# A change to a kernel

A Trainium2 kernel in Tile. Each change is traced through the code before it is run; then its result is given, and at the end why.

## The inputs

From the reference program:

~~~python
D_MODEL = 1024
BATCH = 1
SEQ = 1024
DEPTH = 1
BRANCH_WIDTH = D_MODEL
N_BRANCHES = 3
CHUNK = 128
GMLP_GROUPS = 8
GMLP_GROUP_DIM = BRANCH_WIDTH // GMLP_GROUPS
CONV_WIDTH = 31
XATTN_HEADS = 4
XATTN_HEAD_DIM = BRANCH_WIDTH // XATTN_HEADS
MEM_LEN = 256
OFF_A_U = 0
OFF_A_V = OFF_A_U + BRANCH_WIDTH
OFF_A_G = OFF_A_V + BRANCH_WIDTH
OFF_B_A = OFF_A_G + BRANCH_WIDTH
OFF_B_B = OFF_B_A + BRANCH_WIDTH
OFF_B_G = OFF_B_B + BRANCH_WIDTH
OFF_C_Q = OFF_B_G + BRANCH_WIDTH
OFF_C_G = OFF_C_Q + BRANCH_WIDTH
OFF_MERGE = OFF_C_G + BRANCH_WIDTH
N_IN = OFF_MERGE + N_BRANCHES * D_MODEL
RMS_EPS = 1e-6
LN_EPS = 1e-5
kernel_name = "hybrid_gmlp_conformer_xattn_gated_merge"
_first_inputs = setup_inputs
_narrow_inputs = setup_inputs
~~~

The reference program's inputs, by name, type and shape:

~~~text
x: float32 [1, 1024, 1024]
mem: float32 [1, 256, 1024]
norm_g: float32 [1, 1024]
mem_norm_g: float32 [1, 1024]
w_in: float32 [1, 1024, 11264]
gmlp_ln_g: float32 [1, 1024]
gmlp_ln_b: float32 [1, 1024]
w_s: float32 [1, 8, 128, 128]
b_s: float32 [1, 8, 128]
conv_w: float32 [1, 31, 1024]
conv_b: float32 [1, 1024]
conv_ln_g: float32 [1, 1024]
conv_ln_b: float32 [1, 1024]
w_kv: float32 [1, 1024, 2048]
w_branch: float32 [1, 3, 1024, 1024]
w_out: float32 [1, 1024, 1024]
final_norm_g: float32 [1024]
~~~

## The kernel

This version passes the check below. Parts that the changes do not touch are left out, as marked.

~~~python
from contextlib import ExitStack
import concourse.bass as bass
import concourse.tile as tile
from concourse import mybir
from concourse.masks import make_identity
from concourse._compat import with_exitstack
F32 = mybir.dt.float32
F32R = mybir.dt.float32r
AF = mybir.ActivationFunctionType
ALU = mybir.AluOpType
AX = mybir.AxisListType
PSUM = bass.MemoryType.PSUM
DRAM = bass.MemoryType.DRAM
P = 128
D = 1024
S = 1024
KT = D // P
TT = S // P
H = 512
M = 256
MT = M // P
# ... lines 22 to 25 left out
RMS_EPS = 1e-6
LN_EPS = 1e-5
BLK_U, BLK_V, BLK_GA, BLK_BA, BLK_BB, BLK_GB, BLK_Q, BLK_GC, BLK_M0 = range(9)
(COL_NORM, COL_MEMN, COL_CLG, COL_CLB, COL_CB, COL_LNG, COL_LNB) = range(0, 56, 8)
# ... lines 30 to 36 stand in the diff
    wpool = ctx.enter_context(tc.tile_pool(name="wpool", bufs=2))
    slots = ctx.enter_context(tc.tile_pool(name="slots", bufs=NSLOT))
    small = ctx.enter_context(tc.tile_pool(name="small", bufs=2))
    dram = ctx.enter_context(tc.tile_pool(name="dram", bufs=1, space=DRAM))
    ps1 = ExitStack()
    bank1 = ps1.enter_context(tc.tile_pool(name="bank1", bufs=8, space=PSUM))
    uid = [0]
    def nm(s):
        uid[0] += 1
        return f"{s}_{uid[0]}"
    def slot(dt=F32, shape=(P, 1024), s="s"):
        return slots.tile(list(shape), dt, tag="slot", name=nm(s))
    def op(shape=(P, 2, H), s="op"):
        return wpool.tile(list(shape), F32R, tag="op", name=nm(s), bufs=NOP)
    def half(s="u"):
        return wpool.tile([P, H], F32, tag="half", name=nm(s), bufs=NHALF)
    def bank(s="b"):
        return bank1.tile([P, H], F32, tag="b", name=nm(s))
    def f(ap):
        return ap.bitcast(F32)
    def split(src, hi, lo):
        A.copy(hi, src)
        V.tensor_tensor(lo, src, f(hi), ALU.subtract)
    def keep(ins):
        tc.keep_in_program_order(ins)
    def raw_load(src, pin=False):
        raw = wpool.tile([P, 1024], F32, tag="raw", name=nm("raw"), bufs=NRAW)
        ins = nc.sync.dma_start(out=raw, in_=src)
        if pin:
            keep(ins)
        return raw
    def wchunk(src, raw=None):
        hi, lo = op((P, 1024), "whi"), op((P, 1024), "wlo")
        split(raw_load(src) if raw is None else raw, hi, lo)
        return hi, lo
    def flat(ps):
        return ps.rearrange("p a b -> p (a b)")
    def rsqrt(a, w):
        s = small.tile([P, w], F32, tag=f"rs_s{w}", name=nm("rs_s"))
        y = small.tile([P, w], F32, tag=f"rs_y{w}", name=nm("rs_y"))
        t = small.tile([P, w], F32, tag=f"rs_t{w}", name=nm("rs_t"))
        A.activation(out=s, in_=a, func=AF.Sqrt)
        V.reciprocal(out=y, in_=s)
        V.tensor_tensor(t, y, y, ALU.mult)
        V.tensor_tensor(t, t, a, ALU.mult)
# ... lines 82 to 102 stand in the diff
        else:
            sq = slot(shape=(P, w), s="sq")
            A.activation(out=sq, in_=src, func=AF.Square)
            V.tensor_tensor(acc_tile, acc_tile, sq, ALU.add)
    def store(dst, src):
        G.dma_start(out=dst, in_=src)
    def load(src, dt=F32, shape=(P, 1024), s="ld", eng=None):
        t = slot(dt, shape, s)
        (eng or (nc.sync if dt == F32 else G)).dma_start(out=t, in_=src)
        return t
    def spill(s, dt=F32, shape=(P, S)):
# ... lines 114 to 159 stand in the diff
    def k_out(e, ps):
        hd, e2 = divmod(e, 2)
        if e2 == 0:
            kks[hd] = slot(F32R, (P, 2, 2, M), "k")
        kk = kks[hd]
        tmp = half("kt")
        V.tensor_tensor(tmp[:, :M], ps[:, :M], mrb, ALU.mult)
        split(tmp[:, :M], kk[:, 0, e2, :], kk[:, 1, e2, :])
        if e2 == 1:
            store(kdram[hd], f(kks.pop(hd)))
    late = []
    xg = [None] * KT
    def x_gain(k):
        v = xr[k][:, :H]
        xg[k] = slot(F32R, (P, 2, H), "xg")
# ... lines 175 to 208 stand in the diff
        V.scalar_tensor_tensor(out=v, in0=v, scalar=c1(COL_NORM, k), in1=rb[:, c * H:(c + 1) * H],
                               op0=ALU.mult, op1=ALU.mult)
# ... lines 211 to 230 stand in the diff
                    k = 2 * c + kk2
                    ws = slice(kk2 * H, (kk2 + 1) * H)
# ... lines 233 to 239 stand in the diff
            tmp = half("vt")
            A.activation(out=tmp, in_=pst[m], func=AF.Copy, scale=mr[:, m:m + 1])
            for hh in range(2):
                hs = slice(hh * HD, (hh + 1) * HD)
                split(tmp[:, hs], vv[hh][:, 0, m, :], vv[hh][:, 1, m, :])
        for hh in range(2):
            store(vdram[hf * 2 + hh], f(vv[hh]))
    T1, T2, T3, T4 = [], [], [], []
    def combine(k):
        b11, b12 = xr[k][:, :H], xr[k][:, H:]
        b21, b22 = xr[k + 4][:, :H], xr[k + 4][:, H:]
        t1, t2 = half("t1"), half("t2")
        for lst, o, x0, x1 in ((T1, t1, b12, b11), (T2, t2, b22, t1), (T3, b12, b22, b12), (T4, b21, b21, t2)):
            V.tensor_tensor(o, x0, x1, ALU.subtract)
            q = slot(F32R, (P, 2, H), "T")
            split(o, q[:, 0, :], q[:, 1, :])
            lst.append(q)
    nx = 0
    vadram = spill("vad", shape=(TT, P, D))
    for th in range(2):
        va = [slot(s="va") for _ in range(4)]
        for ch in range(2):
            pst = [bank() for _ in range(4)]
            for c in range(4):
                hi, lo = wchunk(None, raw_load(wv[ch * 4 + c], True))
                for t in range(4):
                    ts_ = slice(t * P, (t + 1) * P)
                    for kk2 in range(2):
                        k = 2 * c + kk2
                        q = B[k // 4][1][k % 4] if th else xg[k]
                        ws = slice(kk2 * H, (kk2 + 1) * H)
                        for j, (a, w) in enumerate(((0, hi), (1, hi), (0, lo))):
                            T.matmul(pst[t], q[:, a, ts_], w[:, ws], start=(k == 0 and j == 0),
                                     stop=(k == KT - 1 and j == 2))
# ... lines 274 to 284 stand in the diff
                elif i % 2 == 0:
                    x_norm(i // 2, 0)
                    x_norm(i // 2 + 4, 0)
                else:
                    combine(i // 2)
            for t in range(4):
                A.activation(out=va[t][:, ch * H:(ch + 1) * H], in_=pst[t], func=AF.Gelu_apprx_tanh,
                             scale=1.0 if th else xrs[:, t:t + 1])
        mv = small.tile([P, 4, 2], F32, tag="mv", name=nm("mv"))
        for t in range(4):
            st = small.tile([P, 2, 6], F32, tag="st", name=nm("st"))
            for hf in range(2):
                V.bn_stats(out=st[:, hf, :], in_=va[t][:, hf * H:(hf + 1) * H])
            V.bn_aggr(out=mv[:, t, :], in_=st)
        va_a = small.tile([P, 4], F32, tag="vaa", name=nm("va_a"))
        V.tensor_scalar(va_a, mv[:, :, 1], LN_EPS, None, ALU.add)
        vr = rsqrt(va_a, 4)
        vm = small.tile([P, 4], F32, tag="vam", name=nm("va_m"))
        V.scalar_tensor_tensor(out=vm, in0=mv[:, :, 0], scalar=-1.0, in1=vr, op0=ALU.mult, op1=ALU.mult)
        for t in range(4):
            A.activation(out=va[t], in_=va[t], func=AF.Identity, scale=vr[:, t:t + 1], bias=vm[:, t:t + 1])
            store(vadram[th * 4 + t], va[t])
    pend = []
    def prod(ps, w, m, start, stop):
        for k in range(4):
            ks = slice(k * P, (k + 1) * P)
            for j, (a, b) in enumerate(((0, 0), (0, 1), (1, 0))):
                T.matmul(ps, w[:, a, ks], m[k][:, b, :], start=(start and k == 0 and j == 0),
                         stop=(stop and k == 3 and j == 2), skip_group_check=not start)
    def operand(src):
        o = op()
        split(src, o[:, 0, :], o[:, 1, :])
        return o
    def pair(blk, p, consume):
        r0, r1 = raw_load(wf[blk, 2 * p]), raw_load(wf[blk, 2 * p + 1])
        a11, a12, a21, a22 = r0[:, :H], r0[:, H:], r1[:, :H], r1[:, H:]
        s1, s2, s3, s4 = [wpool.tile([P, H], F32, tag="sum", name=nm("sum"), bufs=NSUM) for _ in range(4)]
        V.tensor_tensor(s1, a21, a22, ALU.add)
        V.tensor_tensor(s2, s1, a11, ALU.subtract)
        o11 = operand(a11)
        x, z = bank("x"), bank("z")
        prod(x, o11, B[0][0], True, True)
        p1 = half("p1")
        A.copy(p1, x)
        if pend:
            pend.pop(0)()
        o12 = operand(a12)
        V.tensor_tensor(s3, a11, a21, ALU.subtract)
        V.tensor_tensor(s4, a12, s2, ALU.subtract)
        prod(z, o12, B[1][0], True, True)
        ca, cb = slot(s="ca"), slot(s="cb")
        V.tensor_tensor(ca[:, :H], z, p1, ALU.add)
        if pend:
            pend.pop(0)()
        os2 = operand(s2)
        prod(x, os2, T2, False, True)
        u2 = half("u2")
        A.copy(u2, x)
        os1 = operand(s1)
        y = bank("y")
        prod(y, os1, T1, True, True)
        os3 = operand(s3)
        prod(x, os3, T3, False, True)
        u3 = half("u3")
        A.copy(u3, x)
        V.tensor_tensor(cb[:, H:], y, u3, ALU.add)
        o22 = operand(a22)
        os4 = operand(s4)
        def fin1():
            prod(x, o22, T4, False, True)
        def fin2():
            prod(y, os4, B[1][1], False, True)
            V.tensor_tensor(ca[:, H:], y, u2, ALU.add)
            consume(ca, cb, x)
        pend.extend((fin1, fin2))
    def apply(func):
        def go(ca, cb, x):
            A.activation(out=ca, in_=ca, func=func)
            A.activation(out=cb[:, :H], in_=x, func=func)
            A.activation(out=cb[:, H:], in_=cb[:, H:], func=func)
        return go
    def finish(ca, cb, x):
        A.copy(cb[:, :H], x)
    def kept(fn, then):
        def go(ca, cb, x):
            fn(ca, cb, x)
            then(ca, cb)
        return go
    todo = []
    def pump(n):
        while n and todo:
            try:
                next(todo[0])
                n -= 1
            except StopIteration:
                todo.pop(0)
    cdram = [spill("cd") for _ in range(KT)]
    csum = slot(s="csum")
# ... lines 383 to 396 left out
    def to_dram(dst):
        def go(p):
            def then(ca, cb):
# ... lines 400 to 407 left out
    held = {}
    def hold(key):
        def then(ca, cb):
            held[key] = (ca, cb)
        return then
    def glu(p):
        def then(ca, cb):
# ... lines 415 to 422 left out
        keep(nc.sync.dma_start(out=ws, in_=wst[:, 2 * p:2 * p + 2, :]))
        keep(nc.sync.dma_start(out=bsb.rearrange("p g t -> p (g t)"),
                               in_=bs[:, 2 * p * P:(2 * p + 2) * P].broadcast_to([P, 2 * P])))
        G.affine_select(out=ws, in_=ws, pattern=[[0, 2], [1, P]], compare_op=ALU.is_ge, fill=0.0, base=0,
                        channel_multiplier=-1)
# ... lines 428 to 430 left out
        ps = bank("ws")[:, :2 * P]
# ... lines 432 to 435 left out
    def hold_u(p):
        def then(ca, cb):
# ... lines 438 to 445 left out
    def ugate(p):
        def then(ca, cb):
# ... lines 448 to 469 left out
    def flush():
        while unstored:
            store(*unstored.pop(0))
    def wsum(w, i, j):
        t = slot(F32R, s="ws")
        for n, b in enumerate((SUMB, SUMO)[w][i]):
            src = (wb1, wo)[w][b + j]
            if n:
                G.dma_start(out=f(t), in_=src, accum_op=ALU.add)
            else:
                nc.sync.dma_start(out=f(t), in_=src)
                flush()
            yield
        hi = slot(F32R, s="wsh")
        split(f(t), hi, t)
        unstored.extend(((sdram[w, i, j][0], f(hi)), (sdram[w, i, j][1], f(t))))
        yield
    sums = [wsum(w, i, j) for w in range(2) for i in SUMB for j in range(2)]
    def spump(n):
        while n and sums:
            try:
                next(sums[0])
                n -= 1
            except StopIteration:
                sums.pop(0)
                if not sums:
                    flush()
    bra = {}
    sig, silu, gelu = apply(AF.Sigmoid), apply(AF.Silu), apply(AF.Gelu_apprx_tanh)
    for p in range(4):
        for i, (blk, fn, then) in enumerate((
            (BLK_BB, sig, hold("b")),
            (BLK_BA, finish, glu(p)),
            (BLK_U, gelu, hold_u(p)),
            (BLK_GA, silu, ugate(p)),
            (BLK_GC, silu, to_dram(sgcdram)(p)),
            (BLK_GB, silu, to_dram(sgbdram)(p)),
            (BLK_Q, finish, to_dram(qdram)(p)),
            (BLK_M0, sig, to_dram(gdram[0])(p)),
            (BLK_M0 + 2, sig, to_dram(gdram[2])(p)),
            (BLK_M0 + 1, sig, to_dram(gdram[1])(p)),
        )):
            if p == 3 and i == 9:
                for e in range(NPRE):
                    bra[e] = load(udram[e], s="bra")
            if i == 2:
                spatial_load(p)
            spump(1)
            pair(blk, p, kept(fn, then))
            if i == 3:
                for g in range(2 * p, 2 * p + NVA):
                    vas[g] = va_load(g)
            pump(PUMP[i])
            spump(SPUMP)
    spump(10 ** 6)
    ready = {}
    order = [(n, d) for n in (0, 2) for d in range(KT)]
    raws = []
    def fetch(upto):
        for i in range(len(raws), min(upto, len(order))):
            raws.append(raw_load(wbr[order[i][0] // 2, order[i][1]], True))
    def weights(n, d):
        i = order.index((n, d))
        fetch(i + 1)
        return wchunk(None, raws[i])
    bhi, blo = [None] * KT, [None] * KT
    def branch_tile(e, val):
        bhi[e] = slot(F32R, s="bhi")
        blo[e] = slot(F32R, s="blo")
        split(val, bhi[e], blo[e])
    kv = {}
    def kv_load(hd):
        kv[hd] = (load(kdram[hd], F32R, (P, 2, 2, M), "k"), load(vdram[hd], F32R, (P, 2, MT, HD), "v"))
    for d in range(NRDY):
        ready[0, d] = weights(0, d)
    pend.pop(0)()
    for e in range(NPRE):
        branch_tile(e, bra[e])
    kv_load(0)
    pend.pop(0)()
    ps1.close()
    psum = ctx.enter_context(tc.tile_pool(name="psum", bufs=4, space=PSUM))
    def acc(shape=(P, 2, H)):
        return psum.tile(list(shape), F32, tag="acc", name=nm("acc"))
    def misc():
        return acc()[:, 0, :]
    def proj(n, d, xhi, xlo, between=None):
        hi, lo = ready.pop((n, d), None) or weights(n, d)
        fetch(order.index((n, d)) + 1 + NFETCH)
        ps = acc()
        for k in range(KT):
            if k == 4 and between:
                between()
            ks = slice(k * P, (k + 1) * P)
            for j, (w, m) in enumerate(((hi, xhi), (hi, xlo), (lo, xhi))):
                for hf in range(2):
                    T.matmul(ps[:, hf, :], w[:, ks], m[k][:, hf * H:(hf + 1) * H],
                             start=(k == 0 and j == 0), stop=(k == KT - 1 and j == 2))
        return flat(ps)
    def merge(n, d, between=None):
        g = load(gdram[n][d], s="gate")
        ps = proj(n, d, bhi, blo, between)
        V.tensor_tensor(g, ps, g, ALU.mult)
# ... lines 573 to 590 left out
    def att_softmax(n):
        q = unit.pop(n)
        kk = kv[n // 2][0]
        ps = acc((P, 4, M))
# ... lines 595 to 600 left out
        V.tensor_reduce(out=nmx, in_=ps, axis=AX.X, op=ALU.max)
# ... lines 602 to 604 left out
        for i in range(4):
            A.activation(out=ex[:, i, :], in_=ps[:, i, :], func=AF.Exp, bias=nmx[:, i:i + 1], scale=1.0 / 16.0,
                         accum_out=sm[:, i:i + 1])
        rc = small.tile([P, 4], F32, tag="rc", name=nm("rc"))
        V.reciprocal(out=rc, in_=sm)
# ... lines 610 to 612 left out
    def att_probs(n):
        ex = unit.pop(n)
        ps = acc((P, MT, H))
# ... lines 616 to 618 left out
        hi = slot(F32R, (P, MT, H), "phi")
        lo = slot(F32R, (P, MT, H), "plo")
# ... lines 621 to 627 left out
        ps = acc()
# ... lines 629 to 640 left out
    def events(i):
        for n, at in enumerate(ATT):
# ... lines 643 to 646 left out
        for n, at in enumerate(ATT):
# ... lines 648 to 651 left out
    for e in range(NPRE, KT):
        branch_tile(e, load(udram[e], s="bra"))
        if e == EQ:
            att_q(0)
    merged = [None] * KT
    for d in range(KT):
        merged[d] = merge(0, d, lambda: events(2 * d))
# ... lines 659 to 664 stand in the diff
        if 2 * (e // 2) < NSPILL:
            branch_tile(e, load(brcdram[e], s="brc"))
        else:
            bhi[e] = slot(F32R, s="bhi")
            blo[e] = slot(F32R, s="blo")
            for tb in range(2):
                hs = slice(tb * H, (tb + 1) * H)
                split(unit[2 * (e // 2) + tb][:, e % 2, :], bhi[e][:, hs], blo[e][:, hs])
    cm = []
# ... lines 674 to 680 stand in the diff
    def normed(e):
        V.scalar_tensor_tensor(out=cm[e], in0=cm[e], scalar=c1(COL_CLG, e), in1=crb, op0=ALU.mult, op1=ALU.mult)
        A.activation(out=cm[e], in_=cm[e], func=AF.Silu, bias=c1(COL_CLB, e))
        sg = load(sgbdram[e], s="sgb", eng=G)
        V.tensor_tensor(cm[e], cm[e], sg, ALU.mult)
    for d in range(KT):
        g = merge(2, d, conv_rstd if d == 4 else None)
# ... lines 688 to 704 stand in the diff
                normed(e)
    def swload(w, i, tag):
        r = []
        for j in range(2):
            hl = []
            for v in range(2):
                t = op((P, 1024), "sw") if tag else slot(F32R, s="sw")
                keep(nc.sync.dma_start(out=f(t), in_=sdram[w, i, j][v]))
                hl.append(t)
            r += [(hl[0][:, k * H:(k + 1) * H], hl[1][:, k * H:(k + 1) * H]) for k in range(2)]
        return r
    def top(v, neg=False):
        q = slot(F32R, (P, 2, H), "q")
        if neg:
            A.mul(q[:, 0, :], v, -1.0)
            V.scalar_tensor_tensor(out=q[:, 1, :], in0=v, scalar=-1.0, in1=f(q[:, 0, :]), op0=ALU.mult,
                                   op1=ALU.subtract)
        else:
            split(v, q[:, 0, :], q[:, 1, :])
        return q[:, 0, :], q[:, 1, :]
    def top2(v):
        hi = wpool.tile([P, H], F32R, tag="sum", name=nm("bhi"), bufs=NSUM)
        lo = wpool.tile([P, H], F32R, tag="half", name=nm("blo"), bufs=NHALF)
        split(v, hi, lo)
        return hi, lo
    def oprod(ps, a, w, start):
        for t in range(4):
            ts_ = slice(t * P, (t + 1) * P)
            for k in range(4):
                for j, (i, n) in enumerate(((0, 0), (1, 0), (0, 1))):
                    T.matmul(ps[t], a[k][i][:, ts_], w[k][n], start=(start and k == 0 and j == 0),
                             stop=(k == 3 and j == 2), skip_group_check=not start)
    def gates(r, c):
        t = []
        for j in range(2):
            g = slot(shape=(P, 2, H), s="gate")
            for v in range(2):
                nc.sync.dma_start(out=g[:, v, :], in_=gdram[1][4 * r + 2 * j + v][:, c * H:(c + 1) * H])
            t += [g[:, 0, :], g[:, 1, :]]
        return t
    def copies(ps, mk):
        r = [mk() for _ in range(4)]
        for o, v in zip(r, ps):
            A.copy(o, v)
        return r
    def blend(r, c, ps, add, o):
        g = gates(r, c)
        for t in range(4):
            v = ps[t]
            if add:
                V.tensor_tensor(add[t], v, add[t], ALU.add)
                v = add[t]
            V.tensor_tensor(g[t], v, g[t], ALU.mult)
# ... lines 758 to 765 left out
    px, py = [[pxy[2 * i + j][:, v, :] for j in range(2) for v in range(2)] for i in range(2)]
# ... lines 767 to 772 left out
    p1 = [wpool.tile([P, 1024], F32, tag="raw", name=nm("p1"), bufs=NRAW) for _ in range(2)]
    p1 = copies(px, lambda it=iter(range(4)): (lambda k: p1[k // 2][:, (k % 2) * H:(k % 2 + 1) * H])(next(it)))
# ... lines 775 to 795 left out
    blend(1, 1, py, u3, ALU.subtract)
    oprod(px, sw4, o4, False)
# ... lines 798 to 801 left out
    oprod(py, sw3, o3, False)
    wn = swload(1, "2", False)
    blend(0, 1, py, u2, ALU.add)
    gf = merged
    def gop(v):
        o = op()
        split(v, o[:, 0, :], o[:, 1, :])
        return o[:, 0, :], o[:, 1, :]
    def gop2(v):
        hi = wpool.tile([P, H], F32R, tag="sum", name=nm("ahi"), bufs=NSUM)
        lo = wpool.tile([P, H], F32R, tag="half", name=nm("alo"), bufs=NHALF)
        split(v, hi, lo)
        return hi, lo
    def quad(r, c):
        return [gf[4 * r + k][:, c * H:(c + 1) * H] for k in range(4)]
    def sums4(dst, x0, x1, o=ALU.subtract):
        for d, u, v in zip(dst, x0, x1):
            V.tensor_tensor(d, u, v, o)
    ys = [None] * TT
    fs = small.tile([P, TT, 2], F32, tag="fs", name="fs", bufs=1)
    def yload(r):
        for t in range(4 * r, 4 * r + 4):
            ys[t] = slot(s="y")
            keep(nc.sync.dma_start(out=ys[t], in_=x[t * P:(t + 1) * P, :]))
    def yadd(r, c, ps, last=0, o=ALU.add):
        cs = slice(c * H, (c + 1) * H)
        for t in range(4):
            i = 4 * r + t
            v = ys[i][:, cs]
            V.tensor_tensor(v, v, ps[t], o)
            if last:
                sq = wpool.tile([P, 1024], F32, tag="raw", name=nm("fsq"), bufs=NRAW)
                A.activation(out=sq[:, :H], in_=v, func=AF.Square, accum_out=fs[:, i, c:c + 1])
                V.tensor_tensor(v, v, fg[:, cs], ALU.mult)
            if last == 2:
                a = small.tile([P, 1], F32, tag="fa", name=nm("fa"))
                V.tensor_tensor(a, fs[:, i, 0:1], fs[:, i, 1:2], ALU.add)
                V.tensor_scalar(a, a, 1.0 / D, RMS_EPS, ALU.mult, ALU.add)
                rr = rsqrt(a, 1)
                rows = slice(i * P, (i + 1) * P)
                if i == 3:
                    A.activation(out=ys[i][:, H:], in_=ys[i][:, H:], func=AF.Copy, scale=rr)
                    A.dma_start(out=out[rows, H:], in_=ys[i][:, H:])
                    V.tensor_scalar(ys[i][:, :H], ys[i][:, :H], rr, None, ALU.mult)
                    nc.sync.dma_start(out=out[rows, :H], in_=ys[i][:, :H])
                else:
                    A.activation(out=ys[i], in_=ys[i], func=AF.Copy, scale=rr)
                    nc.sync.dma_start(out=out[rows, :], in_=ys[i])
    a11, a12, a21, a22 = quad(0, 0), quad(1, 0), quad(0, 1), quad(1, 1)
    o = [gop(v) for v in a11]
    oprod(px, o, w, True)
    o, w = [gop2(v) for v in a12], wn
    wn = swload(1, "6", False)
    yload(0)
    fg = load(fng.broadcast_to([P, D]), s="fg")
    s1 = [slot(shape=(P, 2, H), s="s1") for _ in range(2)]
# ... lines 858 to 861 left out
    yadd(0, 0, px)
    oprod(py, o, w, True)
    o, w = [gop(v) for v in a11], wn
    wn = swload(1, "5", False)
    yadd(0, 0, py, 1)
    oprod(px, o, w, False)
    o, w = [gop2(v) for v in s1], wn
    wn = swload(1, "7", False)
    yadd(0, 1, px, 0, ALU.subtract)
    oprod(py, o, w, True)
# ... lines 872 to 874 left out
    yadd(1, 1, py)
    oprod(px, o, w, False)
    o, w = [gop2(v) for v in a22], wn
    wn = swload(1, "3", False)
    yadd(1, 1, px, 1, ALU.subtract)
    oprod(px, o, w, False)
    sums4(a12, a12, a11, ALU.add)
    o, w = [gop(v) for v in a12], wn
    yadd(1, 0, px, 2)
    oprod(py, o, w, False)
# ... lines 885 to 895 stand in the diff
NPRE = 3
NRDY = 2
NFETCH = 3
NSLOT = 39
NRAW = 3
NOP = 6
# ... lines 902 to 907 stand in the diff
    n = w.shape[1] // P
    return np.ascontiguousarray(w.reshape(KT, P, n, P).transpose(2, 1, 0, 3)).reshape(n, P, KT * P)
def _pack_t(w):
    import numpy as np
    return np.ascontiguousarray(w.reshape(4, 2, P, 2, H).transpose(3, 0, 2, 1, 4)).reshape(8, P, 2 * H)
def _col(v):
    return v.reshape(KT, P).T
def kernel(**inputs):
# ... lines 916 to 920 left out
    mem = i["mem"][0]
    w_in = i["w_in"][0]
    w_kv = i["w_kv"][0]
    conv_w = i["conv_w"][0]
    cw = conv_w.T.reshape(KT, P, TAPS).transpose(1, 0, 2).reshape(P, KT * TAPS)
    vecs = [_col(i[n][0]) for n in ("norm_g", "mem_norm_g", "conv_ln_g", "conv_ln_b", "conv_b", "gmlp_ln_g", "gmlp_ln_b")]
    arrays = {
        "in_xt": x.T.reshape(KT, P, S),
        "in_x": x,
# ... lines 930 to 937 stand in the diff
        "in_wst": i["w_s"][0].transpose(2, 0, 1),
        "in_bs": i["b_s"][0].reshape(1, D),
        "in_cols": np.concatenate(vecs + [cw], axis=1),
        "in_fng": i["final_norm_g"].reshape(1, D),
# ... lines 942 to 945 left out
    out = nc.dram_tensor("out_0", (S, D), F32, kind="ExternalOutput").ap()
    with tile.TileContext(nc) as tc:
        trunk(tc, *args, out)
    r = run_bass_kernel_spmd(nc, [arrays], core_ids=[0])
    return r.results[0]["out_0"].reshape(1, S, D)
~~~

## The check

Each version is built for the chip and then run in the instruction-level simulator with its race detector on. The run must end, and the outputs must be finite and agree with the reference within bounds. A version can fail by a data race, a semaphore race, a deadlock, NaN or inf, wrong values, a read of memory that it has not written, or a refusal by the build. The simulator fills memory that was never written with NaN and refuses most reads of bytes that still belong to an earlier tile. Tile gives a tile its slot at its first write; tiles of one tag take their slots in the order in which the code first writes them, while other ready work may be reordered; a deadlock over slots is found when the kernel is built.

## Change 1, to the kernel above

~~~diff
--- before.py
+++ after.py
@@ -30,7 +30,7 @@
 COL_CW = 56
 NCOL = COL_CW + KT * TAPS
 @with_exitstack
-def trunk(ctx, tc, xt, x, memt, wf, wv, wkf, wkv, wbr, wb1, wo, wst, bs, cols, fng, out):
+def trunk(ctx, tc, xt, x, memt, wf, wv, wkf, wkv, mem, wbr, wb1, wo, wst, bs, cols, fng, out):
     nc = tc.nc
     V, A, G, T = nc.vector, nc.scalar, nc.gpsimd, nc.tensor
     const = ctx.enter_context(tc.tile_pool(name="const", bufs=1))
@@ -82,21 +82,32 @@
         V.tensor_scalar(t, t, -0.5, 1.5, ALU.mult, ALU.add)
         V.tensor_tensor(y, y, t, ALU.mult)
         return y
-    def mean_rsqrt(ssum, n, eps, ps):
-        for i in range(n):
-            T.matmul(ps[:, i:i + 1], ssum[:, i * P:(i + 1) * P], ones[:, 0:1], start=True, stop=True)
+    def mean_rsqrt(ss, n, eps):
         a = small.tile([P, n], F32, tag=f"ms{n}", name=nm("ms"))
-        V.tensor_scalar(a, ps[:, :n], 1.0 / D, eps, ALU.mult, ALU.add)
+        V.tensor_scalar(a, ss, 1.0 / D, eps, ALU.mult, ALU.add)
         return rsqrt(a, n)
-    def spread(r, n, dst, mk):
+    def diagonals(r, n):
+        rh = small.tile([P, n], F32R, tag=f"rh{n}", name=nm("rh"))
+        rl = small.tile([P, n], F32R, tag=f"rl{n}", name=nm("rl"))
+        split(r, rh, rl)
+        groups = []
         for i0 in range(0, n, 4):
             w = min(4, n - i0)
+            dg = wpool.tile([P, 2, 4, P], F32R, tag="op", name=nm("dg"), bufs=NOP)
+            for j, v in enumerate((rh, rl)):
+                V.tensor_tensor(dg[:, j, :w, :], ident[:, None, :].broadcast_to([P, w, P]),
+                                f(v)[:, i0:i0 + w, None].broadcast_to([P, w, P]), ALU.mult)
+            groups.append((i0, w, dg))
+        return groups
+    def spread(groups, dst, mk):
+        for i0, w, dg in groups:
             ps = mk()
-            for i in range(w):
-                dg = small.tile([P, P], F32, tag="dg", name=nm("dg"), bufs=4)
-                V.tensor_scalar(dg, ident, r[:, i0 + i:i0 + i + 1], None, ALU.mult)
-                T.matmul(ps[:, i * P:(i + 1) * P], ones, dg, start=True, stop=True)
+            for j in range(2):
+                T.matmul(ps[:, :w * P], onesr, dg[:, j, :w, :].rearrange("p a b -> p (a b)"), start=(j == 0),
+                         stop=(j == 1))
             A.copy(dst[:, i0 * P:(i0 + w) * P], ps[:, :w * P])
+    def square(src, dst):
+        A.activation(out=src, in_=src, func=AF.Square, accum_out=dst)
     def sumsq(src, acc_tile, first, w):
         if first:
             A.activation(out=acc_tile, in_=src, func=AF.Square)
@@ -114,46 +125,54 @@
         return dram.tile(list(shape), dt, name=nm(s))
     ones = const.tile([P, P], F32, name="ones")
     G.memset(ones, 1.0)
-    onesd = const.tile([P, P], F32, name="onesd")
-    G.memset(onesd, 1.0 / D)
+    onesd = const.tile([P, P], F32R, name="onesd")
+    onesr = const.tile([P, P], F32R, name="onesr")
     ident = const.tile([P, P], F32, name="ident")
     make_identity(nc, ident)
     col = const.tile([P, NCOL], F32, name="col")
     A.dma_start(out=col, in_=cols)
     def c1(base, k):
         return col[:, base + k:base + k + 1]
-    ahead = []
-    def kv_ahead(n):
-        i = len(ahead)
-        while i < min(n, 2 * KT):
-            t = slot(s="kvraw")
-            keep(nc.sync.dma_start(out=t, in_=wkf[i] if i < KT else wkv[i - KT]))
-            ahead.append(t)
-            i += 1
-    ahead.append(slot(s="kvraw"))
     mraw = [slot(shape=(P, 4, M), s="mraw") for _ in range(2)]
-    keep(nc.sync.dma_start(out=ahead[0][:, :H], in_=wkf[0][:, :H]))
-    keep(nc.sync.dma_start(out=mraw[0][:, :2, :], in_=memt[0][:, :2, :]))
-    keep(nc.sync.dma_start(out=mraw[0][:, 2:, :], in_=memt[0][:, 2:, :]))
-    keep(nc.sync.dma_start(out=ahead[0][:, H:], in_=wkf[0][:, H:]))
-    keep(nc.sync.dma_start(out=mraw[1], in_=memt[1]))
-    kv_ahead(2)
+    kraw = [slot(s="kvraw") for _ in range(KT)]
     xr = [None] * KT
+    def sload(dst, src):
+        keep(nc.sync.dma_start(out=dst, in_=src))
+    def kload(i, v=slice(0, 2 * H)):
+        sload(kraw[i][:, v], wkf[i][:, v])
+    def mload(j):
+        v = slice(2 * (j % 2), 2 * (j % 2) + 2)
+        sload(mraw[j // 2][:, v, :], memt[j // 2][:, v, :])
     def x_load(k):
         xr[k] = slot(s="xr")
-        keep(nc.sync.dma_start(out=xr[k], in_=xt[k]))
+        sload(xr[k], xt[k])
+    kload(0, slice(0, H))
+    mload(0)
+    kload(0, slice(H, 2 * H))
+    for j in range(1, 4):
+        mload(j)
+        kload(j)
+    mtok = [slot(s="mtok") for _ in range(MT)]
+    kload(4)
+    for t in range(MT):
+        sload(mtok[t], mem[t * P:(t + 1) * P, :])
+    warm = bank("warm")
+    for _ in range(NWARM):
+        T.matmul(warm[:, :P], ones, ones, start=True, stop=True)
+    A.copy(onesr, ones)
+    A.mul(onesd, ones, 1.0 / D)
     mhi2 = [slot(F32R, (P, 4, M), "mhi") for _ in range(2)]
     mlo2 = [slot(F32R, (P, 4, M), "mlo") for _ in range(2)]
     mhi = [mhi2[k // 4][:, k % 4, :] for k in range(KT)]
     mlo = [mlo2[k // 4][:, k % 4, :] for k in range(KT)]
-    for k in range(KT):
+    def mem_gain(k):
         src = mraw[k // 4][:, k % 4, :]
         A.activation(out=mhi[k], in_=src, func=AF.Copy, scale=c1(COL_MEMN, k))
         V.scalar_tensor_tensor(out=mlo[k], in0=src, scalar=c1(COL_MEMN, k), in1=f(mhi[k]),
                                op0=ALU.mult, op1=ALU.subtract)
     mrb = const.tile([P, M], F32, name="mrb")
-    xsum = slot(s="xsum")
-    kv_ahead(3)
+    mss = small.tile([P, MT], F32, tag="mss", name="mss", bufs=1)
+    xss = small.tile([P, TT], F32, tag="xss", name="xss", bufs=1)
     kdram = [spill("kd", F32, (P, 2, 2, M)) for _ in range(HEADS)]
     vdram = [spill("vd", F32, (P, 2, MT, HD)) for _ in range(HEADS)]
     kks = {}
@@ -175,34 +194,51 @@
         A.activation(out=xg[k][:, 0, :], in_=v, func=AF.Copy, scale=c1(COL_NORM, k))
         V.scalar_tensor_tensor(out=xg[k][:, 1, :], in0=v, scalar=c1(COL_NORM, k), in1=f(xg[k][:, 0, :]),
                                op0=ALU.mult, op1=ALU.subtract)
-    for e in range(KT):
-        kv_ahead(e + NAHEAD)
-        x_load(e)
-        if e:
-            hi, lo = wchunk(None, ahead[e])
-        else:
-            hi, lo = op((P, 1024), "whi"), op((P, 1024), "wlo")
-            for v in (slice(0, H), slice(H, 2 * H)):
-                split(ahead[0][:, v], hi[:, v], lo[:, v])
-        ps = bank()
-        for k in range(KT):
-            ks = slice(k * P, (k + 1) * P)
-            for j, (w, m) in enumerate(((hi, mhi), (hi, mlo), (lo, mhi))):
-                T.matmul(ps[:, :M], w[:, ks], m[k], start=(k == 0 and j == 0), stop=(k == KT - 1 and j == 2))
-        late.append((e, ps))
-        if e == 0:
-            msum = slot(s="msum")[:, :M]
-            for k in range(KT):
-                sumsq(mraw[k // 4][:, k % 4, :], msum, k == 0, M)
-        if e == E0:
-            mr = mean_rsqrt(msum, MT, RMS_EPS, bank())
-        if e == E1:
-            spread(mr, MT, mrb, bank)
-        if e >= E1:
-            while late:
-                k_out(*late.pop(0))
-        if e >= XLAG:
-            x_gain(e - XLAG)
+    vraw = [None] * KT
+    def v_load(i):
+        if i < KT:
+            vraw[i] = slot(s="kvraw")
+            sload(vraw[i], wkv[i])
+    for g in range(2):
+        pst = [bank() for _ in range(4)]
+        for j in range(4):
+            i = 4 * g + j
+            if i == 0:
+                hi, lo = op((P, 1024), "whi"), op((P, 1024), "wlo")
+                for kk2 in range(2):
+                    v = slice(kk2 * H, (kk2 + 1) * H)
+                    split(kraw[0][:, v], hi[:, v], lo[:, v])
+                    mem_gain(kk2)
+            else:
+                hi, lo = wchunk(None, kraw[i])
+                if g == 0:
+                    mem_gain(2 * j)
+                    mem_gain(2 * j + 1)
+            for kk2 in range(2):
+                k = 2 * j + kk2
+                for e in range(4):
+                    ks = slice(kk2 * H + e * P, kk2 * H + (e + 1) * P)
+                    for n, (w, m) in enumerate(((hi, mhi), (hi, mlo), (lo, mhi))):
+                        T.matmul(pst[e][:, :M], w[:, ks], m[k], start=(k == 0 and n == 0),
+                                 stop=(k == KT - 1 and n == 2))
+            if i < 3:
+                kload(5 + i)
+            x_load(i)
+            if i >= 5:
+                v_load(i - 5)
+            if i == 3:
+                for t in range(MT):
+                    square(mtok[t], mss[:, t:t + 1])
+                mr = mean_rsqrt(mss, MT, RMS_EPS)
+                mdg = diagonals(mr, MT)
+            if i == 5:
+                spread(mdg, mrb, bank)
+            if i >= 4:
+                x_gain(i - 4)
+            if i >= 6:
+                for _ in range(2):
+                    k_out(*late.pop(0))
+        late.extend((4 * g + e, pst[e]) for e in range(4))
     B = [[[None] * 4 for _ in range(2)] for _ in range(2)]
     def x_norm(k, c):
         v = xr[k][:, c * H:(c + 1) * H]
@@ -211,20 +247,24 @@
         q = slot(F32R, (P, 2, H), "B")
         split(v, q[:, 0, :], q[:, 1, :])
         B[k // 4][c][k % 4] = q
-    nsq = 0
+    xtok = {}
+    def xt_load(t):
+        xtok[t] = slot(s="xtok")
+        sload(xtok[t], x[t * P:(t + 1) * P, :])
     def squares(n):
-        nonlocal nsq
-        for k in range(nsq, min(nsq + n, KT)):
-            sumsq(xr[k], xsum, k == 0, S)
-            nsq = k + 1
+        for _ in range(n):
+            t = min(xtok)
+            square(xtok.pop(t), xss[:, t:t + 1])
+            if t + NRAW < TT:
+                xt_load(t + NRAW)
     for hf in range(2):
         pst = [bank() for _ in range(MT)]
         for c in range(4):
-            kv_ahead(KT + hf * 4 + c + NAHEAD)
-            hi, lo = wchunk(None, ahead[KT + hf * 4 + c])
             i = hf * 4 + c
-            if i < XLAG:
-                x_gain(KT - XLAG + i)
+            hi, lo = wchunk(None, vraw[i])
+            v_load(i + 3)
+            if i < 4:
+                x_gain(4 + i)
             for m in range(MT):
                 ms = slice(m * P, (m + 1) * P)
                 for kk2 in range(2):
@@ -233,7 +273,13 @@
                     for j, (a, w) in enumerate(((mhi, hi), (mlo, hi), (mhi, lo))):
                         T.matmul(pst[m], a[k][:, ms], w[:, ws], start=(k == 0 and j == 0),
                                  stop=(k == KT - 1 and j == 2))
-            if i >= SQ0:
+            if i < 2:
+                for _ in range(2):
+                    k_out(*late.pop(0))
+            if i == 1:
+                for t in range(NRAW):
+                    xt_load(t)
+            if i >= 3:
                 squares(1)
         vv = [slot(F32R, (P, 2, MT, HD), "v") for _ in range(2)]
         for m in range(MT):
@@ -274,11 +320,13 @@
                 i = ch * 4 + c
                 if th == 0:
                     if i == 0:
-                        squares(KT)
-                        xrs = mean_rsqrt(xsum, TT, RMS_EPS, bank())
+                        squares(3)
+                        xrs = mean_rsqrt(xss, TT, RMS_EPS)
+                        xdg = diagonals(xrs, TT)
+                    elif i == 1:
                         rb = slot(s="rb")
-                        spread(xrs, TT, rb, bank)
-                    else:
+                        spread(xdg, rb, bank)
+                    if i >= 1:
                         for _ in range(2 if i == 7 else 1):
                             x_norm(nx, 1)
                             nx += 1
@@ -659,6 +707,13 @@
         events(2 * d + 1)
         pump(PUMPA)
     pump(10 ** 6)
+    csr = wchunk(None, csum)
+    def tokmean(v):
+        ps = acc()
+        for hf in range(2):
+            for j in range(2):
+                T.matmul(ps[:, hf, :], onesd, v[j][:, hf * H:(hf + 1) * H], start=(j == 0), stop=(j == 1))
+        return ps
     for d in range(NRDY):
         ready[2, d] = weights(2, d)
     for e in range(KT):
@@ -674,7 +729,18 @@
     csq = crb = crs = None
     def conv_rstd():
         nonlocal crs
-        crs = mean_rsqrt(csq, TT, LN_EPS, misc())
+        ps = flat(tokmean(wchunk(None, csq)))
+        a, s, y = slot(s="ca"), slot(s="cs"), slot(s="crb")
+        for hf in range(2):
+            v = slice(hf * H, (hf + 1) * H)
+            V.tensor_scalar(a[:, v], ps[:, v], LN_EPS, None, ALU.add)
+            A.activation(out=s[:, v], in_=a[:, v], func=AF.Sqrt)
+            V.reciprocal(out=y[:, v], in_=s[:, v])
+            V.tensor_tensor(s[:, v], y[:, v], y[:, v], ALU.mult)
+            V.tensor_tensor(s[:, v], s[:, v], a[:, v], ALU.mult)
+            V.tensor_scalar(s[:, v], s[:, v], -0.5, 1.5, ALU.mult, ALU.add)
+            V.tensor_tensor(y[:, v], y[:, v], s[:, v], ALU.mult)
+        crs = y
     def center(e):
         V.tensor_tensor(cm[e], cm[e], csum, ALU.subtract)
         sumsq(cm[e], csq, e == 0, S)
@@ -688,17 +754,13 @@
         V.tensor_tensor(merged[d], merged[d], g, ALU.add)
         if d == 0:
             cm = [load(cdram[e], s="cm", eng=G) for e in range(KT)]
-            ps = acc()
-            for hf in range(2):
-                T.matmul(ps[:, hf, :], onesd, csum[:, hf * H:(hf + 1) * H], start=True, stop=True)
-            A.copy(csum, flat(ps))
+            A.copy(csum, flat(tokmean(csr)))
             csq = slot(s="csq")
         if d < 4:
             center(2 * d)
             center(2 * d + 1)
         if d == 4:
-            crb = slot(s="crb")
-            spread(crs, TT, crb, misc)
+            crb = crs
             normed(0)
         elif d > 4:
             for e in range(3 * d - 14, min(3 * d - 11, KT)):
@@ -885,11 +947,6 @@
     yadd(0, 1, py, 2)
 SPUMP = 2
 NVA = 2
-SQ0 = 8
-E0 = 2
-E1 = 4
-XLAG = 4
-NAHEAD = 5
 NSPILL = 2
 ATT = (1, 3, 5, 7, 9, 11, 12, 13)
 EQ = 7
@@ -902,6 +959,7 @@
 NSUM = 4
 NHALF = 4
 PUMPA = 8
+NWARM = 10
 PUMP = (6, 4, 6, 3, 6, 8, 6, 6, 5, 7)
 def _pack_f(w):
     import numpy as np
@@ -930,8 +988,9 @@
         "in_memt": mem.T.reshape(2, 4, P, M).transpose(0, 2, 1, 3),
         "in_wf": _pack_f(w_in).reshape(11, KT, P, KT * P),
         "in_wv": _pack_t(w_in[:, D:2 * D]),
-        "in_wkf": _pack_f(w_kv[:, :D]),
+        "in_wkf": _pack_f(w_kv[:, :D]).reshape(2, 4, P, 4, 2, P).transpose(0, 3, 2, 4, 1, 5).reshape(KT, P, KT * P),
         "in_wkv": _pack_t(w_kv[:, D:]),
+        "in_mem": mem,
         "in_wbr": np.stack([_pack_f(i["w_branch"][0][n]) for n in (0, 2)]),
         "in_wb1": _pack_t(i["w_branch"][0][1]),
         "in_wo": _pack_t(i["w_out"][0]),
~~~

### Trace

1. Hunks in order.
 - Signature gains `mem`, a DRAM input.
 - `mean_rsqrt` takes a ready [P, n] sum. `diagonals` adds `rh`/`rl` tiles in `small` and `dg` tiles in tag "op". `spread` takes those groups and a bank from `mk()`. `square` is new.
 - `onesd` and `onesr` are F32R. Loads are reordered through `sload`/`kload`/`mload`; `kraw`, `mtok` join tag "slot"; `warm` takes one tile of tag "b"; `mss`, `xss` are added.
 - The K projection becomes two groups of four banks, four chunks each, with `late`, `spread`, `x_gain` and `v_load` at fixed indices.
 - `squares` works on token-major `xtok` tiles.
 - The V loop takes `vraw` and drains the rest of `late`.
 - `xrs`/`rb` are built at i == 0 and i == 1.
 - `csr`, `tokmean` and a new `conv_rstd` use "op" tiles and `acc`.
 - Constants go and `NWARM` comes; `in_wkf` is repacked, `in_mem` added.

2. Names and arguments. `in_mem` follows `in_wkv` as `mem` follows `wkv`. The line that builds `args` is left out, so the mapping is seen only through that matching order. The removed names `SQ0`, `E0`, `E1`, `XLAG`, `NAHEAD`, `ahead`, `kv_ahead`, `xsum` and `nsq` have no remaining printed use.

3. Does the repacked `in_wkf` match the slices? `_pack_f` gives (e, P, k, c). The reshape to (2, 4, P, 4, 2, P) names g, e, P, j, kk2, c; the transpose gives g, j, P, kk2, e, c. Row i = 4g + j then has column kk2·512 + e·128 + c. The read is `slice(kk2 * H + e * P, ...)` with k = 2j + kk2. For i = 5, kk2 = 1, e = 2: column 768, which is k = 3, output tile 6, and `late` records 4·1 + 2 = 6. The layout agrees.

4. Are the chunks written before they are read? `kload(0)` comes in two halves, 1 to 4 before the loop, and 5, 6, 7 at i = 0, 1, 2. All eight precede their use. `mload(0..3)` fill both `mraw` tiles, and chunk j uses `mem_gain(2j)`, `mem_gain(2j + 1)` just before its matmuls. `vraw[0..2]` load at i = 5, 6, 7 and `v_load(i + 3)` follows in the V loop. These reads all have writers.

5. Is the new statistic legal and right? `square` writes the square over `src` and sums along the free axis. `mtok` has tokens on partitions, so `mss[:, t]` is the token's sum over D. `diagonals` multiplies `ident` by the split r, and `onesr` spreads the diagonal across partitions by two F32R matmuls. For n = 2, w = 2 and N = 256; for n = 8, two groups of N = 512 fill one bank each. The Trainium skill's PSUM page limits one matmul output to one bank, which holds here. `onesr` and `onesd` are written by `A.copy`/`A.mul` before any matmul reads them.

6. Tag "slot", 39 tiles, at the early peak. Near the end of the K loop: mhi/mlo 4, xr 8, xg 4, vraw 3, k 1, and a last kvraw, about 21. In the V loop: 4 + 8 + 8 + 3 + 1 + `xtok` 3 + `v` 2 to 4, about 31. Neither reaches 39.

7. Tag "op", 6 tiles. At i = 3 the pair and `mdg` take 3; i = 4 makes 5; i = 5 needs two, of which one comes from the finished pair of i = 3. `mdg` waits for `spread` at i = 5, after that pair's matmuls. With only this tag in view, nothing closes a cycle.

8. Tag "b" now. `bank1` has `bufs=8`, and each tile is [P, 512] F32, one bank. `warm` is written by ten matmuls and read by nobody; it is released after them.
 - g = 0: `pst = [bank() for _ in range(4)]`, all four first written at i = 0, since e runs 0 to 3 inside kk2 = 0. Banks held: 4.
 - After i = 3: `late.extend((4 * g + e, pst[e]) for e in range(4))`. These tiles still have a reader to come, `k_out`.
 - g = 1: four new tiles, all first written at i = 4. Banks held: 8.
 - i = 5: `spread(mdg, mrb, bank)`. It has one group, so one `mk()`, and its matmul is the first write of a ninth tile of tag "b".
 Is any of the eight released before that write? This is the question to follow.

9. The four g = 0 tiles are released only after `k_out` for e = 0 to 3. Those calls stand under `if i >= 6`, two at i = 6 and two at i = 7. Could the scheduler move them ahead of `spread`? The multiply in `k_out` is `V.tensor_tensor(tmp[:, :M], ps[:, :M], mrb, ALU.mult)`. It reads `mrb`, whose only writer is `A.copy(dst[:, i0 * P:(i0 + w) * P], ps[:, :w * P])` in this same `spread`. So it cannot run first.

10. The four g = 1 tiles: their accumulation ends at i = 7, and their reader is `k_out` for e = 4 to 7, called in the V loop at i = 0 and 1. It also multiplies by `mrb`. So they wait on the same copy.

11. Does `spread` get a bank ahead of g = 1? Tiles of one tag are first written in code order, and `pst[3]` of g = 1 is first written at i = 4, before `spread` at i = 5. So `spread` stands ninth after the eight live ones. The `warm` bank does not help: the count of eight is taken with it already returned. The cycle is: ninth bank waits for a release, every release waits for `k_out`, `k_out` waits for `mrb`, `mrb` waits for the ninth bank.

12. Did the old loop have the same count? It used one bank per e: by e = 4, five banks in `late`, with one for the mean and one for the spread, at most seven. The margin that existed there is gone with two groups of four.

13. Remaining places, briefly. For `xdg`, the spread at i == 1 comes with four V-gate banks held and `late` drained in the V loop, so two banks are free. `csr` takes 2 "op" tiles and `ready` 4, exactly 6; `tokmean(csr)` follows `proj(2, 0)`, and new weights are first needed at d = 2, so that tag does not lock. In `conv_rstd`, live slots are about 16 + 8 + 8 + `csq` + gate + 3 = 37 of 39. `csq` is complete, since `center` ends at d = 3 and the call comes at d = 4. Its values follow the same Newton step as `rsqrt`.

14. Weighing: the values, layouts and operands traced come out right, and the other tags fit. The bank cycle of steps 8 to 11 does not depend on timing, because eight live tiles all depend on the write that needs a ninth. The forecast is that the build finds a deadlock over the slots of tag "b" in the K projection, before any instruction is simulated.

Verdict before the run: it deadlocks (chance of passing: 3 in 100).

### Result

The version deadlocked.

~~~text
DeadlockException: Deadlock detected!
Tile b_61_369 (needed by I-370, InstMatmult from kernel.py::106) is waiting for a slot of tag 'b' of pool 'bank1' (bufs=8); all of that tag's slots are held by b_26_135, b_27_136, b_28_137, b_29_138, b_49_300, b_50_301, b_51_302, b_52_303.
If the tiles on a line above must be live at the same time, raise bufs= for their tag or give some of them another tag.
  line 1006, in kernel: with tile.TileContext(nc) as tc:
~~~

## Trying a fix

Steps 8 to 11 found this fault. `b_61_369`, awaited by I-370, is the `spread(mdg, mrb, bank)` tile; `b_26_135` to `b_29_138` and `b_49_300` to `b_52_303` are the two `pst` groups. The repair must supply columns without a ninth tile; `pst` uses half of each bank.

~~~diff
--- before.py
+++ after.py
@@ -233,5 +233,5 @@
                 mdg = diagonals(mr, MT)
             if i == 5:
-                spread(mdg, mrb, bank)
+                spread(mdg, mrb, lambda: late[0][1][:, M:])
             if i >= 4:
                 x_gain(i - 4)
~~~

At i == 5 `late[0][1]` is a finished g = 0 tile holding sums in columns 0 to 255. The spread fills 256 to 511, so eight tiles suffice. Its `start` clears written bits, not data, and no matmul adds to that bank later. `k_out` reads after the copy. The V loop then holds four late banks plus two. The main remaining risks are a hidden fault in left-out lines or the later "slot" count, 37 of 39; both look modest. Chance of passing: 84 in 100.

The patched version passed the check.

The run confirms that eight tiles of tag "b" suffice and that the values agree; the patched version was not run on a chip. The patch cures the fault: the spread shares a finished tile, and the regrouping stays. It gives up nothing visible, since `k_out` already waited for `mrb`. The sentence of the try, "no matmul adds to that bank later", is false: the spread's second matmul, `start=(j == 0)`, adds there, in columns 256 to 511 only.

## Why change 1 failed

The rule comes from the check's description: a tile takes its slot at its first write, and tiles of one tag are first written in code order. If a deferred reader's input is made through a tile of its own, that tile therefore needs a slot beside all the tiles of the same tag that were first written earlier and still wait for that reader. Before the change, `k_out` was deferred with one bank per e, so at most five banks waited on `mrb` when `spread` asked for its own.

On a chip. The build stops while the instructions are being ordered, so no program exists and nothing reaches a chip.

The trace in hindsight. The forecast was right, and steps 8 to 11 decided it. Step 12's "at most seven" recounts correctly: five in `late`, one for the mean, one for the spread.

Step 13 errs in "so two banks are free": with four banks held, `late` drained and nothing else listed, 8 − 4 = 4. Two would hold only while the V loop's last two banks were still unread. Its conclusion that `xdg`'s two groups fit is unaffected.

Step 2 rests on the left-out line that builds `args`. The failing build settled the bank doubt only; the patched version then ran to the end and passed, which bears out that mapping, the values and the other tags.

To carry over. When a loop is regrouped so that several tiles of one tag stay live for a deferred reader, count the live tiles of the tag at the point where that reader's own input is produced, including any new tile of that tag that producing it needs.
